# A change to a kernel

A Trainium2 kernel in raw Bass. Each change is traced through the code before it is run; then its result is given, and at the end why.

## The inputs

From the reference program:

~~~python
D_MODEL = 2048
BATCH = 1
SEQ = 256
DEPTH = 1
CHUNK = 64
Q_BLOCK = 128
SB_HEADS = 8
SB_HEAD_DIM = 128
D_SB = SB_HEADS * SB_HEAD_DIM
D_CONV = D_MODEL // 2
CONV_WIDTH = 31
D_FF = 4 * D_MODEL
EPS = 1e-6
IN_SPLITS = (D_SB, D_SB, D_SB, D_CONV, D_CONV, D_MODEL, D_MODEL)
D_IN = sum(IN_SPLITS)
MEM_LEN = 256
RMS_EPS = 1e-6
DN_HEAD_DIM = 128
DN_WIDTH = D_MODEL // 2
DN_HEADS = DN_WIDTH // DN_HEAD_DIM
DN_CONV = 4
DN_CHUNK = 64
RW_HEAD_DIM = 64
RW_WIDTH = D_MODEL - DN_WIDTH
RW_HEADS = RW_WIDTH // RW_HEAD_DIM
RW_DECAY_LORA = 64
RW_AAA_LORA = 64
RW_GATE_LORA = 128
RW_GN_EPS = 64e-5
DN_COLS = 4 * DN_WIDTH + 2 * DN_HEADS
RW_COLS = 3 * RW_WIDTH + RW_DECAY_LORA + RW_AAA_LORA + RW_GATE_LORA
IN_COLS = DN_COLS + RW_COLS
XA_HEADS = 4
XA_HEAD_DIM = 128
XA_WIDTH = XA_HEADS * XA_HEAD_DIM
FFN_HIDDEN = 4 * D_MODEL
_drawn_inputs = setup_inputs
def setup_inputs(seed=0):
    out = dict(first_inputs(seed))
    for name, value in second_inputs(seed + 1).items():
        if name != "x":
            out[name + "_2"] = value
    return out
def setup_inputs(seed=0):
    import zlib
    import numpy as np
    out = dict(_drawn_inputs(seed))
    spreads = {}
    factors = {'g_conv_ln': 3.865,
     'b_conv_ln': 4.654,
     'g_post_mix': 3.362,
     'g_pre_mlp': 3.772,
     'g_post_mlp': 4.06,
     'mix_norm_w_2': 4.854,
     'dn_norm_w_2': 64.0,
     'rw_w2_2': 64.0,
     'rw_a0_2': 5.393,
     'rw_a2_2': 5.964,
     'rw_k_k_2': 64.0,
     'rw_k_a_2': 8.0,
     'rw_ln_w_2': 175.908,
     'rw_ln_b_2': 200.0,
     'xa_norm_w_2': 42.911,
     'mem_norm_w_2': 43.053,
     'ffn_norm_w_2': 35.328,
     'final_norm_w_2': 21.082}
    for name, (base, spread) in spreads.items():
        noise = np.random.default_rng([zlib.crc32(name.encode()), seed]).standard_normal(out[name].shape)
        drawn = base * np.exp(spread * noise) if base else spread * noise
        out[name] = jnp.asarray(drawn.astype(out[name].dtype))
    for name, factor in factors.items():
        out[name] = (out[name] * factor).astype(out[name].dtype)
    return out
~~~

## The kernel

This version passes the check below. Parts that the changes do not touch are left out, as marked.

~~~python
from contextlib import ExitStack
import numpy as np
import concourse.bass as bass
from concourse import mybir
F32 = mybir.dt.float32
F32R = mybir.dt.float32r
ALU = mybir.AluOpType
ACT = mybir.ActivationFunctionType
AX = mybir.AxisListType
P = 128
T = 256
D = 2048
# ... lines 13 to 28 left out
    at, out = 0, {}
# ... lines 30 to 47 left out
    before = (i[:, None] < i[None, :]).astype(np.float32)
# ... lines 49 to 65 left out
        self.k0, self.x_from, self.bias, self.tiles, self.norm = k0, x_from, bias, tiles, norm
# ... lines 67 to 91 left out
    def at(self, name, r=0):
        return r * len(self.names) + self.names.index(name) + 1
    def done(self, ins, name, r=0):
# ... lines 95 to 103 left out
def build_program(nc, a, out):
    plan = Plan()
    ctx = ExitStack()
    with ctx:
        base = 16640
        top = [base]
        def at(name, shape, dt, offset=None):
            size = 4 * int(np.prod(shape[1:]))
            if offset is None:
                offset = top[0]
                top[0] += (size + 31) // 32 * 32
            return nc.alloc_sbuf_tensor_at(name, shape, dt, offset=offset)
        def sem(name):
            return ctx.enter_context(nc.semaphore(name))
# ... lines 118 to 144 left out
        p4 = ctx.enter_context(nc.psum_tensor("p4", [P, 4, 512], F32))
        ps = [p4[:, n] for n in range(4)]
# ... lines 147 to 203 left out
        def run_blocks(eng, n, unroll, body, after=None, each=None):
            whole = n // unroll
            if after is None and each is None and whole > 1:
                with eng.Fori(0, whole) as i:
                    for v in range(unroll):
                        body(i, v)
            else:
                for t in range(whole * unroll):
# ... lines 212 to 214 left out
            for v in range(n - whole * unroll):
                body(whole, v)
                if after:
                    after(whole * unroll + v)
        def wide(slab):
            return slab.rearrange("p (a b) n -> p a (b n)", b=2)
        def load_weights(sp, g, part=0):
# ... lines 222 to 234 left out
            def block(i, v):
                first = sp.snap(g.n0 + (i * g.unroll + v) * g.bw) if not isinstance(i, int) else g.n0 + (i * g.unroll + v) * g.bw
                for j in range(g.groups):
# ... lines 238 to 240 left out
                    sp.dma_start(wide(raw[:, slot]) if g.tokens else raw[:, slot],
                                 w[:, k:k + g.kg, bass.ds(first, g.bw)]).then_inc(raw_in[slot], 16)
# ... lines 243 to 248 left out
        def split_lo_one(dve, g, j):
            slot, turn, s = g.slab(0, 0, j)
            dve.wait_ge(hi_ready, s + 1)
            nc.vector.tensor_tensor(lo[:, slot], raw[:, slot], hi[:, slot].bitcast(F32), ALU.subtract).then_inc(lo_ready, 1)
# ... lines 253 to 260 left out
        def take_half(act, g, i, v):
# ... lines 262 to 269 left out
            else:
                for t in range(2):
                    c = g.bias + 2 * (i * g.unroll + v) + t
                    ins = nc.scalar.activation(half[:, t], pg[:, par, t, T:2 * T], ACT.Identity,
                                               bias=vec[:, bass.ds(c, 1)])
                ins.then_inc(half_out, 1)
        def gemm_act(act, g, after=None, follows=None, each=None, left=0, after_first=False):
# ... lines 277 to 288 left out
        def split_lo(dve, g, i, v, each=None, left=0):
            for j in range(g.groups - left):
# ... lines 291 to 293 left out
                nc.vector.tensor_tensor(lo[:, slot, :, wide_], raw[:, slot, :, wide_], hi[:, slot, :, wide_].bitcast(F32),
                                        ALU.subtract).then_inc(lo_ready, 1)
                if each:
                    each()
        def evacuate(dve, g, i, v):
# ... lines 299 to 301 left out
            if g.tokens:
                dve.wait_ge(slab_used, g.slab(i, v, g.groups - 1)[2] + 1 + RING)
                place = into[:, :, bass.ds(2 * t, 2), off:off + BW]
# ... lines 305 to 307 left out
                elif g.last and isinstance(t, int) and t == g.blocks - 1:
                    for tt, out_of in enumerate((acc_first, evacuated)):
                        nc.vector.tensor_tensor(place[:, tt], place[:, tt], sums[:, tt], ALU.add).then_inc(out_of, 1)
# ... lines 311 to 314 left out
            place = into[:, bass.ds(tile + 2 * t, g.tiles), off:off + T]
# ... lines 316 to 362 left out
            rest = into[:, bass.ds(tile + 2 * t, 2), T:2 * T]
            nc.vector.tensor_tensor(rest, sq[:, :, :], place.bitcast(F32), ALU.subtract).then_inc(evacuated, 1)
        def gemm_dve(dve, g, after=None, follows=None, each=None, left=0, ahead=None):
# ... lines 366 to 395 left out
        def gemm_pe(pe, g, after=None, x_tiles=None, of=None, each=None, begun=0):
# ... lines 397 to 458 left out
        def first_dve(dve, j):
            for k in range(4 * j, 4 * j + 4):
                dve.wait_ge(first_hi, k + 1)
                nc.vector.scalar_tensor_tensor(out=xb[:, k, T:2 * T], in0=resid[:, k], scalar=v1("g_pre_mix", k),
                                               in1=xb[:, k, 0:T].bitcast(F32), op0=ALU.mult,
                                               op1=ALU.subtract).then_inc(x_ready, 1)
# ... lines 465 to 475 left out
        def norm_root(act, n):
# ... lines 477 to 480 left out
            act_link(nc.scalar.activation(rs[:, :], ps[0][:, 0:T], ACT.Ln, scale=1.0 / D, bias=EPS))
# ... lines 482 to 506 left out
        def mem_dve(dve, k):
            dve.wait_ge(mem_hi, k + 1)
            nc.vector.scalar_tensor_tensor(out=xb[:, k, T:2 * T], in0=work[:, MEM + k, PAD:COLS], scalar=v2("mem_norm_w_2", k),
                                           in1=xb[:, k, 0:T].bitcast(F32), op0=ALU.mult,
                                           op1=ALU.subtract).then_inc(x_ready, 1)
        def mem_root_act(act):
            rs_mem = work[:, MEM_RS, PAD:COLS]
            act.wait_ge(mem_sum, DT + 1)
            act_link(nc.scalar.activation(rs_mem, ps[1][:, 0:T], ACT.Ln, scale=1.0 / D, bias=EPS))
            nc.scalar.activation(rs_mem, rs_mem, ACT.Exp, scale=-0.5).then_inc(mem_rs, 1)
        def mem_total(pe):
            pe.wait_ge(mem_sum, DT)
            nc.tensor.matmul(ps[1][:, 0:T], lhsT=const("ones"), rhs=work[:, MEM_SUM, PAD:COLS], start=True,
# ... lines 520 to 534 left out
        def norm_total(pe, n):
            pe.wait_ge(norm_used, DT * (n + 1))
            nc.tensor.matmul(ps[0][:, 0:T], lhsT=const("ones"), rhs=sq_sum[:, :], start=True, stop=True).then_inc(norm_sum, 1)
        xm = small[:, 120:136]
        token_tot, token_std, token_inv = small[:, 128:130], small[:, 136:138], small[:, 138:140]
        def warm(n):
            for _ in range(n):
                nc.tensor.matmul(ps[3][:, 0:T], lhsT=const("ones"), rhs=cst[:, 0:2], start=True, stop=True)
# ... lines 543 to 573 left out
        turned_bank = lambda q: p4[:, 2 * (q % 2):2 * (q % 2) + 2, :]
# ... lines 575 to 651 left out
        def gained_dve(dve, m, gain, k):
            dve.wait_ge(norm_hi, DT * m + k + 1)
            nc.vector.scalar_tensor_tensor(out=xa[:, k, T:2 * T], in0=resid[:, k], scalar=gain(k),
                                           in1=xa[:, k, 0:T].bitcast(F32), op0=ALU.mult,
                                           op1=ALU.subtract).then_inc(x_ready, 1)
# ... lines 657 to 663 left out
        def norm_pe(pe, n, k0=0, k1=DT):
            for k in range(k0, k1):
                pe.wait_ge(norm_sq, DT * n + k + 1)
                ins = nc.tensor.matmul(ps[0][:, 0:T], lhsT=const("ones"), rhs=sq[:, k % 2],
# ... lines 668 to 671 left out
        def norm_split_dve(dve, m, x, src, off, tile0, gain, x_tiles, tmp=half, k0=0, k1=DT):
            for k in range(k0, k1 + 1):
# ... lines 674 to 679 left out
                if k > k0:
                    dve.wait_ge(norm_hi, DT * m + k)
                    nc.vector.tensor_tensor(x[:, k - 1, T:2 * T], tmp[:, (k - 1) % 2],
                                            x[:, k - 1, 0:T].bitcast(F32), ALU.subtract).then_inc(x_ready, 1)
# ... lines 684 to 779 left out
        both = lambda name: const(name)[:, None, :].to_broadcast([P, 2, P])
        def att_pe(pe, m):
            h = m // 2
            if m % 2 == 0 and h > 0:
# ... lines 784 to 786 left out
                nc.tensor.matmul(ps[3][:, 0:P], lhsT=vt[:, 0], rhs=la[:, 0:P], start=True, stop=True)
                nc.tensor.matmul(ps[3][:, P:T], lhsT=vt[:, 0], rhs=la[:, P:T], start=True, stop=False)
                nc.tensor.matmul(ps[3][:, P:T], lhsT=vt[:, 1], rhs=la[:, T:3 * P], start=False,
# ... lines 790 to 792 left out
            if m % 2 == 0:
# ... lines 794 to 799 left out
                nc.tensor.matmul(ps[0][:, 0:T], lhsT=k[:, 0:P], rhs=q, start=True, stop=True)
                nc.tensor.matmul(ps[0][:, T:3 * P], lhsT=k[:, P:T], rhs=q[:, P:T], start=True,
                                 stop=True).then_inc(att_z, 1)
                nc.tensor.transpose(ps[2][:, 0:P], v[:, 0:P], const("ident"))
                nc.tensor.transpose(ps[2][:, P:T], v[:, P:T], const("ident")).then_inc(att_vp, 1)
            else:
                pe.wait_ge(att_sp, h + 1)
                nc.tensor.matmul(diag(ps[1][:, 0:3 * P]), lhsT=const("upto"), rhs=diag(la), start=True, stop=True)
                nc.tensor.matmul(ps[1][:, P:T], lhsT=const("upto"), rhs=la[:, P:T], start=True, stop=False)
                nc.tensor.matmul(ps[1][:, P:T], lhsT=const("ones"), rhs=la[:, T:3 * P], start=False,
                                 stop=True).then_inc(att_s, 1)
        def att_act(act, m):
            h = m // 2
            if m % 2 == 0 and h > 0:
                act.wait_ge(att_o, h)
                nc.scalar.activation(xb[:, h - 1, 0:T], ps[3][:, 0:T], ACT.Copy).then_inc(att_hi, 1)
            if h >= SB_H:
                return
            if m % 2 == 0:
# ... lines 819 to 821 left out
                nc.scalar.activation(vt[:, :, :], ps[2][:, 0:T].rearrange("p (a b) -> p a b", a=2),
# ... lines 823 to 830 left out
        def att_dve(dve, m):
            h = m // 2
            if m % 2 == 0 and h > 0:
                dve.wait_ge(att_hi, h)
                nc.vector.tensor_tensor(xb[:, h - 1, T:2 * T], ps[3][:, 0:T], xb[:, h - 1, 0:T].bitcast(F32),
                                        ALU.subtract).then_inc(att_lo, 1)
            if h >= SB_H:
                return
            if m % 2 == 0:
# ... lines 840 to 842 left out
                nc.vector.tensor_scalar(zs[:, :], ps[0][:, 0:3 * P], SB_D ** -0.5, None, ALU.mult).then_inc(att_zs, 1)
# ... lines 844 to 846 left out
                nc.vector.tensor_tensor(diag(la), diag(la), both("before"), ALU.mult).then_inc(att_sp, 1)
            else:
                dve.wait_ge(att_s, h + 1)
                dve_link(nc.vector.tensor_tensor(zs[:, :], zs[:, :], ps[1][:, 0:3 * P], ALU.subtract))
# ... lines 851 to 854 left out
        def ln_sum_pe(pe, c0, c1):
            pe.wait_ge(conv_done, 1)
            pe.wait_ge(att_zs, SB_H)
            for c in range(c0, c1):
                ins = nc.tensor.matmul(ps[0][:, 0:T], lhsT=const("ones"), rhs=work[:, TY + c, PAD:COLS],
# ... lines 860 to 862 left out
        def ln_pe(pe, m):
            if m == 2:
                pe.wait_ge(ln_sq, 1)
                for c in range(8):
                    ins = nc.tensor.matmul(ps[1][:, 0:T], lhsT=const("ones"), rhs=work[:, 16 + c, PAD:COLS],
                                           start=(c == 0), stop=(c == 7))
                ins.then_inc(ln_var, 1)
        def ln_act(act, m):
# ... lines 871 to 873 left out
            if m == 2:
                act.wait_ge(ln_var, 1)
                act_link(nc.scalar.activation(rs[:, :], ps[1][:, 0:T], ACT.Ln, scale=1.0 / CV, bias=EPS))
# ... lines 877 to 886 left out
        def ln_mid_dve(dve):
            dve.wait_ge(ln_sum, 1)
            nc.vector.scalar_tensor_tensor(out=conv_y, in0=ps[0][:, None, 0:T].to_broadcast([P, 8, T]),
                                           scalar=-1.0 / CV, in1=conv_y, op0=ALU.mult, op1=ALU.add).then_inc(ln_mid, 1)
        def ln_dve(dve, m):
# ... lines 892 to 905 left out
            if m == 6:
                dve.wait_ge(ln_hi, 1)
                nc.vector.tensor_tensor(xb[:, 8:16, T:2 * T], conv_y, xb[:, 8:16, 0:T].bitcast(F32),
                                        ALU.subtract).then_inc(x_ready, 16)
# ... lines 910 to 918 left out
        def merge_dve(dve, m):
            if m >= 1:
                dve.wait_ge(merged_hi, m)
                nc.vector.tensor_tensor(pair(xa, m - 1, T, 2 * T), pair(gates(TGS), m - 1),
                                        pair(xa, m - 1).bitcast(F32), ALU.subtract).then_inc(x_ready, 2)
            if m < 8:
                dve.wait_ge(evacuated, g_cvo.b0 + m + 3)
                nc.vector.tensor_tensor(pair(gates(TGS), m), pair(gates(TGS), m), pair(gates(TGC), m),
                                        ALU.add).then_inc(merged, 1)
        def last_slab(g):
            return g.s0 + g.blocks * g.groups - 1
        def blocks_out(eng, g):
            eng.wait_ge(evacuated, g.b0 + g.blocks + 2)
        def v2(name, i=0):
            c = NV1 + V2[name] + i
            return vec[:, c:c + 1]
        w2in = a["w_in_2"]
        DQ, DK, DV, DZ, RR, RK, RV, RL, RG, GA, GB = 0, 8, 16, 24, 32, 40, 48, 56, 57, 58, 59
        g_dn = Gemm(plan, "dn", w2in, D, 0, 1024, xa, "normed", (work, DQ, PAD), norm=4)
        g_gab = Gemm(plan, "gab", w2in, D, 4096, BW, xa, "normed", (work, GA, PAD), tiles=1, norm=4)
        g_vz = Gemm(plan, "dn vz", w2in, D, 1024, 3072, xa, "normed", (work, DK, PAD), norm=4)
        g_rl = Gemm(plan, "rw lora", w2in, D, 4112 + 3072, BW, xa, "normed", (work, RL, PAD), norm=4)
        g_rk = Gemm(plan, "rw k", w2in, D, 4112 + 1024, 1024, xa, "normed", (work, RK, PAD), norm=4)
        g_rr = Gemm(plan, "rw r", w2in, D, 4112, 1024, xa, "normed", (work, RR, PAD), norm=4)
        g_rv = Gemm(plan, "rw v", w2in, D, 4112 + 2048, 1024, xa, "normed", (work, RV, PAD), norm=4)
        g_oa = Gemm(plan, "w_out dn", a["w_out_2"], D // 2, 0, D, xb, "add", (resid, 0, 0))
        g_ob = Gemm(plan, "w_out rw", a["w_out_2"], D // 2, 0, D, xb, "add", (resid, 0, 0), x_from=8, k0=D // 2)
        g_xq = Gemm(plan, "xa_q", a["xa_wq_2"], D, 0, 512, xa, "normed", (work, 8, PAD), norm=5, single=range(2))
        g_xo = Gemm(plan, "xa_o", a["xa_wo_2"], 512, 0, D, xb, "add", (resid, 0, 0), single=range(8))
        ff2 = []
        for p in range(FF_PIECES):
            ff2 += [Gemm(plan, f"w1_{p}", a["ffn_w1_2"], D, p * D, D, xa, "relu2", (xb, 0, 0), norm=6),
                    Gemm(plan, f"w2_{p}", a["ffn_w2_2"], D, 0, D, xb, "tokens add", (acc, 0, PAD), k0=p * D)]
        def over(name, shape, region, byte):
            start = {"xa": xa_at, "xb": xb_at, "work": work_at}[region]
            return at(name, shape, F32, start + byte)
        masks = over("masks", [P, LEVELS, HALF], "work", 60 * COLS * 4)
        dnc = over("dnc", [P, 24, T], "xb", 0)
        slot = lambda name, n: over(name, [P, 8, P], "xb", 4096 * n)
        dn_at_, dn_n, dn_e, dn_v = (slot(f"dn_{x}", n) for n, x in ((0, "attn"), (1, "n"), (6, "e"), (7, "v")))
        dn_xx = over("dn_xx", [P, 2, 2, 4, HALF], "xb", 4096 * 2)
        dn_xt = slot("dn_xt", 3)
        dn_nm, dn_tt = (over(f"dn_{x}", [P, 8, HALF], "xb", 4096 * n) for n, x in ((4, "nm"), (5, "tt")))
        dn_eq = over("dn_eq", [P, 4, P], "xb", 4096 * 2)
        dn_v0 = over("dn_v0", [P, 4, P], "xb", 4096 * 6)
        dn_s1 = over("dn_s1", [P, 4, P], "xb", 4096 * 6 + 2048)
        dn_v1 = over("dn_v1", [P, 4, P], "xb", 4096 * 5)
        dn_k0 = sq[:, :, :].rearrange("p a (b c) -> p (a b) c", b=2)
        dn_sq = over("dn_sq", [P, 8, T], "xb", 0)
        dn_rr = over("dn_rr", [P, 8, T], "xb", 8192)
        dn_s8 = sq_sum
        shift_d = at("shift_d", [P, 2, T], F32)
        gt, gc, eg, nbeg = small[:, 0:32], small[:, 32:48], small[:, 48:64], small[:, 64:80]
        ea, rw_mid, fac, omka = small[:, 80:81], small[:, 81:97], small[:, 97:105], small[:, 105:113]
        al = small[0:2 * DN_H, 113:115]
        rw_c = over("rw_c", [P, 16, P + 1], "work", 8 * COLS * 4)
        rw_ep = over("rw_ep", [P, 16, P + 1], "work", 0)
        rw_em = over("rw_em", [P, 16, P + 1], "work", 16 * COLS * 4)
        rw_d = over("rw_d", [P, 8, T], "work", 24 * COLS * 4)
        rw_bn = rw_d
        rw_kf = over("rw_kf", [P, 8, T], "work", 0)
        rw_vt = over("rw_vt", [P, 8, 2, P], "work", 8 * COLS * 4)
        rw_bt = over("rw_bt", [P, 8, P], "work", 16 * COLS * 4)
        rw_kt = over("rw_kt", [P, 8, P], "work", 16 * COLS * 4 + 4096)
        rw_tt = over("rw_tt", [P, 8, HALF], "work", GA * COLS * 4)
        rw_kk = over("rw_kk", [P, 8, T], "xb", 16384)
        rw_a = over("rw_a", [P, 8, T], "xb", 16384 + 8192)
        rw_lw = [over("rw_lw0", [P, 512], "xb", 18432), over("rw_lw1", [P, 512], "xb", 22528)]
        rw_nm = [over(f"rw_nm{c}", [P, 8, HALF], "xa", 2048 * c) for c in range(2)]
        rw_rh = over("rw_rh", [P, 4, RW_D], "xa", 4096)
        rw_sa = [over(f"rw_sa{c}", [P, 4, RW_D], "xa", 5120 + 1024 * c) for c in range(2)]
        rw_st = over("rw_st", [P, 2, RW_D], "xa", 7168)
        rw_xx = over("rw_xx", [P, 2, 2, 4, HALF], "xa", 8192)
        rw_xt = over("rw_xt", [P, 8, P], "xa", 12288)
        rw_mat = {n: over("rw_" + n, [P, 8, P], "xa", 16384 + 4096 * i) for i, n in enumerate(("ba", "ka", "br", "kr"))}
        rw_g2 = over("rw_g2", [P, 1024], "xa", 20480)
        xs = over("xs", [P, 8, T], "work", 16 * COLS * 4)
        xp = over("xp", [P, 8, T], "work", 16 * COLS * 4 + 8192)
        xv = over("xv", [P, 4, 2, P], "work", 16 * COLS * 4 + 16384)
        inv_pe = [x + s_ for l in range(LEVELS) for x in ([f"t{l}", f"u{l}"] if l else ["t0"]) for s_ in "ab"]
        inv_dve = ["m0a", "m0b", "m1a", "u0a", "m1b", "u0b"]
        for l in range(1, LEVELS):
            inv_dve += ([f"m{l + 1}a", f"m{l + 1}b"] if l + 2 < LEVELS else []) + [f"u{l}a", f"u{l}b"]
        inv_act = [f"t{l}{s_}" for l in range(1, LEVELS) for s_ in "ab"] + ["xt"]
# ... lines 1003 to 1009 stand in the diff
            for l in range(LEVELS):
                for s_, (n, four) in FOUR.items():
                    if l < last:
                        (S.first if not l else S.pool or S.dve).wait(pe, f"m{l}{s_}", r)
                    if l:
                        S.dve.wait(pe, f"u{l - 1}{s_}", r)
                    for m in range(4):
                        if l == last:
                            ins = nc.tensor.matmul(half4(2 * n)[LOW, m], lhsT=upper[:, 4 * n + m], rhs=xx[LOW, n, 0, m],
                                                   start=True, stop=True)
                            continue
                        for h, o in swapped:
                            if l:
                                ins = nc.tensor.matmul(half4(2 * n)[o, m], lhsT=nm[l % len(nm)][h, 4 * n + m], rhs=xx[h, n, 0, m],
                                                       start=True, stop=True)
                            else:
                                ins = nc.tensor.matmul(half4(2 * n)[h, m], lhsT=nm[0][h, 4 * n + m], rhs=const("ident")[h, h],
                                                       start=True, stop=True)
                    S.pe.done(ins, f"t{l}{s_}", r)
                yield
                if not l:
                    continue
                for s_, (n, four) in FOUR.items():
# ... lines 1033 to 1047 stand in the diff
            yield
            for l in range(1, LEVELS):
                h = slice(0, P) if l + 1 < LEVELS else LOW
                for s_, (n, four) in FOUR.items():
                    S.pe.wait(act, f"t{l}{s_}", r)
                    if l > 1:
                        S.pe.wait(act, f"u{l - 1}{s_}", r)
                    S.act.done(nc.scalar.activation(tt[h, four], half4(2 * n)[h], ACT.Copy), f"t{l}{s_}", r)
                if l + 1 == LEVELS:
                    S.dve.wait(act, f"u{l - 1}b", r)
                    for h, o in swapped:
                        ins = nc.scalar.activation(xt[h, :, h].rearrange("p (n m) c -> p n m c", n=2), xx[o, :, 1], ACT.Copy)
                    S.act.done(ins, "xt", r)
                yield
                yield
        mask = lambda l: masks[:, l, None, :].to_broadcast([P, 4, HALF])
        eye = masks[:, LEVELS - 1, None, :].to_broadcast([P, 4, HALF])
        def inverse_m0_dve(S, r, n_, nm):
            for s_, (n, four) in FOUR.items():
                S.first.done(nc.vector.tensor_tensor(nm[0][:, four], n_[:, four, LOW], mask(0), ALU.mult), f"m0{s_}", r)
        def inverse_x0_dve(dve, S, r, nm, xx):
            S.first.wait(dve, "m0b", r)
            for h, o in swapped:
                ins = nc.vector.tensor_tensor(xx[o, :, 1], masks[h, LEVELS - 1, None, None, :].to_broadcast([HALF, 2, 4, HALF]),
                                              nm[0][h].rearrange("p (n m) c -> p n m c", n=2), ALU.subtract)
            dve_link(ins)
        def inverse_first_dve(dve, S, r, xx):
            for s_, (n, four) in FOUR.items():
                S.pe.wait(dve, f"t0{s_}", r)
                S.dve.done(nc.vector.tensor_tensor(xx[:, n, 0], eye, half4(2 * n), ALU.subtract), f"u0{s_}", r)
        def inverse_dve(dve, S, r, n_, nm, xx, xt, begun=False):
            last = LEVELS - 1
            if begun:
                yield
            for l in range(1 if begun else 0, LEVELS):
                for s_, (n, four) in FOUR.items():
                    S.pe.wait(dve, f"t{l}{s_}", r)
                    if l + 1 < last and not S.pool:
                        S.dve.done(nc.vector.tensor_tensor(nm[0][:, four], n_[:, four, LOW], mask(l + 1), ALU.mult),
                                   f"m{l + 1}{s_}", r)
                    if not l:
                        S.dve.done(nc.vector.tensor_tensor(xx[:, n, 0], eye, half4(2 * n), ALU.subtract), f"u0{s_}", r)
                yield
                if not l:
                    continue
                for s_, (n, four) in FOUR.items():
# ... lines 1094 to 1102 stand in the diff
            def __init__(self, name, pe, dve, act, pool=None):
                self.pool = Steps(sem(f"{name}_pool"), pool) if pool else None
                self.pe, self.dve, self.act = (Steps(sem(f"{name}_{e}"), x) for e, x in
                                               (("pe", pe), ("dve", dve), ("act", act)))
                self.first = self.dve
        all4 = p4[:, :, :].rearrange("p a (b c) -> p (a b) c", b=2)
        dn_tap, dn_acc, dn_sig, dn_silu = [sem("dn_" + n) for n in ("tap", "acc", "sig", "silu")]
        z_sig, z_done = sem("z_sig"), sem("z_done")
        dn_block = lambda m: g_dn.b0 + m if m < g_dn.blocks else g_vz.b0 + m - g_dn.blocks
        conv_at = lambda m: {10: 22, 11: 18}.get(m, 2 * m)
        def silu_dve(dve, m):
            pair = slice(2 * m, 2 * m + 2)
            dve.wait_ge(dn_sig, m + 1)
            nc.vector.tensor_tensor(work[:, pair, PAD:COLS], work[:, pair, PAD:COLS],
                                    dnc[:, conv_at(m):conv_at(m) + 2], ALU.mult).then_inc(dn_silu, 1)
        def conv_dve(dve, m):
            dve.wait_ge(dn_tap, m + 1)
            for j in range(1, 4):
                for c in (2 * m, 2 * m + 1):
                    acc = dnc[:, conv_at(m) + c % 2]
                    x = work[:, c, PAD - 3 + j:PAD - 3 + j + T]
                    ins = nc.vector.scalar_tensor_tensor(out=acc, in0=x, scalar=v2("dn_conv_w_2", 24 * j + c),
                                                         in1=acc, op0=ALU.mult, op1=ALU.add)
                    if j < 3:
                        seq["dve"] += 1
                        ins.then_inc(dve_seq, 1)
                if j < 3:
                    dve.wait_ge(dve_seq, seq["dve"])
            ins.then_inc(dn_acc, 1)
        def tap_act(act, m):
            act.wait_ge(evacuated, dn_block(m) + 3)
            if m == 11:
                act.wait_ge(dn_silu, 10)
            for c in (2 * m, 2 * m + 1):
                ins = nc.scalar.activation(dnc[:, conv_at(m) + c % 2], work[:, c, PAD - 3:PAD - 3 + T], ACT.Copy,
                                           scale=v2("dn_conv_w_2", c))
            ins.then_inc(dn_tap, 1)
        def conv_act(act, m):
            act.wait_ge(dn_acc, m + 1)
            pair = slice(2 * m, 2 * m + 2)
            nc.scalar.activation(work[:, pair, PAD:COLS], dnc[:, conv_at(m):conv_at(m) + 2], ACT.Sigmoid).then_inc(dn_sig, 1)
        z_pair = lambda v: work[:, DZ + 2 * v:DZ + 2 * v + 2, PAD:COLS]
        def z_act(act, v):
            act.wait_ge(evacuated, dn_block(12 + v) + 3)
            if v:
                act.wait_ge(z_done, v)
            nc.scalar.activation(shift_d[:, :, :], z_pair(v), ACT.Sigmoid).then_inc(z_sig, 1)
        def z_dve(dve, v):
            dve.wait_ge(z_sig, v + 1)
            nc.vector.tensor_tensor(z_pair(v), z_pair(v), shift_d[:, :, :], ALU.mult).then_inc(z_done, 1)
        def vz_dve(dve, v):
            if 1 <= v <= 8:
                silu_dve(dve, 3 + v)
            if v < 8:
                conv_dve(dve, 4 + v)
            if v >= 9:
                z_dve(dve, v - 9)
        def vz_act(act, v):
            if 1 <= v <= 8:
                conv_act(act, 3 + v)
            if v in (2, 3, 4):
                l2_square(act, v - 2)
            if v < 8:
                tap_act(act, 4 + v)
            if v == 4:
                l2_square(act, 3)
            if v >= 9:
                z_act(act, v - 9)
        L2 = Trio("l2", ["sum"], ["done"], ["sq0", "sq1", "ln", "root"])
        GT = Trio("gates2", ["t", "gc"], ["dt", "soft", "g", "t", "gc", "nbeg"], ["beta", "ln", "ea", "eg"])
        l2_rn = work[:, RV:RV + 8, PAD:COLS]
        l2_sq = lambda h: work[:, RR + 2 * h:RR + 2 * h + 2, PAD:COLS]
        def l2_square(act, pair):
            act.wait_ge(dn_silu, pair + 5)
            for h in (2 * pair, 2 * pair + 1):
                ins = nc.scalar.activation(l2_sq(h), work[:, DQ + h:DQ + h + 9:8, PAD:COLS], ACT.Square)
            L2.act.done(ins, f"sq{pair % 2}", pair // 2)
        def l2_sum(pe, b):
            L2.act.wait(pe, "sq1", b)
            for n in range(4):
                ins = nc.tensor.matmul(ps[n].rearrange("p (a b) -> p a b", a=2), lhsT=const("ones"), rhs=l2_sq(4 * b + n),
# ... lines 1184 to 1201 left out
        def gates_act(act):
# ... lines 1203 to 1212 left out
            GT.act.done(nc.scalar.activation(eg, ps[3][:, 0:16], ACT.Exp), "eg")
# ... lines 1214 to 1220 left out
        def gates_dve(dve):
# ... lines 1222 to 1232 left out
            turned = ps[2][:, 0:80].rearrange("p (n x) -> p n x", n=2)[:, :, 0:32].rearrange("p n (c h) -> p n c h", c=2)
# ... lines 1234 to 1237 left out
            GT.dve.done(nc.vector.tensor_copy(gc, ps[3][:, 0:16]), "gc")
# ... lines 1239 to 1244 left out
        def gates_pe(pe):
# ... lines 1246 to 1248 left out
            for c in range(2):
                for n, x in enumerate((s8, gb)):
                    o = 32 * n + 16 * c
                    ins = nc.tensor.transpose(ps[2][:, o:o + 16], x[:, c * P:(c + 1) * P],
# ... lines 1253 to 1256 left out
            GT.pe.done(nc.tensor.matmul(ps[3][:, 0:16], lhsT=const("incl"), rhs=gt[:, 0:16], start=True, stop=True), "gc")
# ... lines 1258 to 1268 left out
        quad = lambda n: p4[:, n:n + 2, :].rearrange("p a (b c) -> p (a b) c", b=4)
# ... lines 1270 to 1272 left out
        def dn_pe(pe, r):
            H = 4 * r
            q2 = lambda base, n: p4[:, base + n // 4, (n % 4) * P:(n % 4 + 1) * P]
# ... lines 1276 to 1311 left out
            yield from inverse_pe(pe, DN, r, dn_n[LOW, :, HIGH], [dn_nm], dn_xx, dn_tt)
            DN.act.wait(pe, "xt", r)
# ... lines 1314 to 1334 left out
            for hh in range(4):
                o = lambda c: p4[:, hh // 2, (hh % 2) * T + c * P:(hh % 2) * T + (c + 1) * P]
# ... lines 1337 to 1341 left out
        def dn_act(act, r):
# ... lines 1343 to 1366 left out
            four = lambda n: ps[n].rearrange("p (b c) -> p b c", b=4)
            for name, bank, to in (("v0", 0, dn_v0), ("s1", 1, dn_s1), ("v1", 3, dn_v1)):
                DN.pe.wait(act, name, r)
                DN.act.done(nc.scalar.activation(to[:, :, :], four(bank), ACT.Copy), name, r)
# ... lines 1371 to 1374 left out
        def dn_dve(dve, r):
            H = 4 * r
            if not r:
                dve_link(nc.vector.memset(dn_xt[HIGH, :, LOW], 0.0))
# ... lines 1379 to 1387 left out
            nc.vector.tensor_tensor(dn_n[LOW], dn_n[LOW], quad(2)[LOW], ALU.mult)
            DN.dve.done(nc.vector.tensor_tensor(dn_n[HIGH, :, LOW], dn_n[HIGH, :, HIGH], quad(2)[HIGH, :, HIGH], ALU.mult),
# ... lines 1390 to 1416 left out
            DN.dve.done(nc.vector.tensor_copy(work[:, DQ + H:DQ + H + 4, PAD:COLS],
                                              p4[:, 0:2, :].rearrange("p a (b c) -> p (a b) c", b=2)), "o", r)
# ... lines 1419 to 1452 left out
        def dn_lo_dve(dve):
            DF.act.wait(dve, "hi")
            DF.dve.done(nc.vector.tensor_tensor(xb[:, 0:8, T:2 * T], dn_o, xb[:, 0:8, 0:T].bitcast(F32), ALU.subtract), "lo")
# ... lines 1456 to 1478 left out
        def shift_dve(dve, g, first, shifted, m):
            dve.wait_ge(evacuated, g.b0 + m + 3)
            t0 = first + 2 * m
            dve_link(nc.vector.tensor_tensor(shift_d[:, :, :], work[:, t0:t0 + 2, PAD - 1:COLS - 1],
                                             work[:, t0:t0 + 2, PAD:COLS], ALU.subtract))
# ... lines 1484 to 1499 left out
        def rwp_pe(pe):
# ... lines 1501 to 1523 left out
            for n, src in enumerate((rw_a, rw_k)):
                for j in range(8):
                    ins = nc.tensor.transpose(p4[:, 2 * n + j // 4, (j % 4) * P:(j % 4 + 1) * P], src[:, j, 0:P],
# ... lines 1527 to 1585 left out
        def rwp_dve(dve):
# ... lines 1587 to 1601 left out
            RP.dve.done(nc.vector.tensor_tensor(rw_c[:, :, :], rw_c[:, :, :], rw_mid[:, :, None].to_broadcast([P, 16, P + 1]),
                                                ALU.subtract), "sc")
# ... lines 1604 to 1644 left out
        rw_up = [x[LOW].rearrange("p a (b c) -> p (a b) c", c=HALF) for x in (sq, half)]
# ... lines 1646 to 1655 left out
        def mat(pe, i, r):
            name, left, right = MATS[i]
            for hh, c in by_half:
                n, j, hb = unit(hh, c), 2 * r + hh // 2, 64 * (hh % 2)
                L, R = left[hb:hb + 64, j, c * P:(c + 1) * P], right[hb:hb + 64, j, c * P:(c + 1) * P]
                bank = mat_banks(i)[:, n // 4] if i or r else p4[:, 2 + n // 4]
# ... lines 1662 to 1669 left out
        halves = (LOW, HIGH)
# ... lines 1671 to 1690 left out
        def tail_pe(pe, r):
            br = rw_mat["br"]
            RW.act.wait(pe, "xt", r)
# ... lines 1694 to 1782 left out
        def ba_act(act, r, upper):
            ba, q = rw_mat["ba"], pgq(1) if r else quad(2)
            if not upper:
# ... lines 1786 to 1789 left out
                RM.act.done(nc.scalar.activation(ba[:, :, LOW], q[:, :, LOW], ACT.Copy), "ba", r)
            else:
                if r >= 2:
                    RW.pe.wait(act, f"t{LEVELS - 1}b", r - 2)
                RM.act.done(nc.scalar.activation(rw_up[r % 2], q[LOW, :, HIGH], ACT.Copy), "up", r)
# ... lines 1795 to 1842 left out
        def rw_dve(dve, r):
            masked = lambda name: (lambda o, i, p_, c_: nc.vector.tensor_tensor(
                o, i, const(name)[p_, None, c_].to_broadcast([64, 8, c_.stop - c_.start]), ALU.mult))
            if r:
                RW.act.wait(dve, "xt", r - 1)
# ... lines 1848 to 1867 left out
        def rw_pool(pool, r):
            if not r:
                pool.wait_ge(slab_used, last_slab(g_rv) + RING)
                for z in (rw_mat["ka"], rw_xt):
                    ins = nc.gpsimd.memset(z[HIGH, :, LOW], 0.0)
# ... lines 1873 to 1875 left out
            for l in range(1, LEVELS - 1):
                if l == 2 and not r:
                    RW.pool.wait(pool, "m1b", r)
                    pool.wait_ge(slab_used, last_slab(g_rv) + 1 + RING)
                    for m in ("br", "kr"):
                        ins = nc.gpsimd.memset(rw_mat[m][HIGH, :, LOW], 0.0)
                    ins.then_inc(zeroed, 1)
                    pool.wait_ge(zeroed, 2)
                for s_, (n, four) in FOUR.items():
# ... lines 1885 to 1890 left out
                    RW.pool.done(nc.gpsimd.tensor_tensor(rw_nm[l % 2][:, four], rw_mat["ba"][:, four, LOW], mask(l),
# ... lines 1892 to 1923 left out
        def rwn_dve(dve):
# ... lines 1925 to 1944 left out
            RN.dve.done(nc.vector.tensor_tensor(xb[:, 8:16, T:2 * T], rw_r, xb[:, 8:16, 0:T].bitcast(F32), ALU.subtract),
# ... lines 1946 to 1949 left out
        four = lambda q: slice(4 * q, 4 * q + 4)
        two = lambda h: slice(2 * h, 2 * h + 2)
# ... lines 1952 to 1960 left out
        def values_pe(pe):
            for n in range(8):
                ins = nc.tensor.transpose(p4[:, 2 + n // 4, (n % 4) * P:(n % 4 + 1) * P], chunk(4 + n // 2, n % 2),
# ... lines 1964 to 2045 left out
        def xat_max(dve, q):
            XA_.pe.wait(dve, f"s{q}")
            dve_link(nc.vector.tensor_reduce(xm[:, four(q)], all4[:, four(q)], AX.X, ALU.max))
            XA_.dve.done(nc.vector.tensor_scalar(xm[:, four(q)], xm[:, four(q)], -XA_D ** -0.5, None, ALU.mult), f"nmax{q}")
# ... lines 2050 to 2058 left out
        def xat_lo(dve, h):
            XA_.act.wait(dve, f"hi{h}")
            XA_.dve.done(nc.vector.tensor_tensor(xb[:, h, T:2 * T], xo_psum(h), xb[:, h, 0:T].bitcast(F32),
                                                 ALU.subtract), f"lo{h}")
# ... lines 2063 to 2255 left out
        def _(dve):
# ... lines 2257 to 2264 left out
            def first_norm():
                yield from fold_steps(dve, 0, 0)
                yield from skip(11)
                for k in range(DT + 2):
                    if k >= 2:
                        dve.wait_ge(norm_hi, k - 1)
                        nc.vector.tensor_tensor(xa[:, k - 2, T:2 * T], x_tmp[:, k % 2], xa[:, k - 2, 0:T].bitcast(F32),
                                                ALU.subtract).then_inc(x_ready, 1)
# ... lines 2273 to 2406 left out
        def _(pe):
# ... lines 2408 to 2413 left out
            for _ in range(11):
                nc.tensor.matmul(ps[3][:, 0:T], lhsT=half[:, 0, 0:P], rhs=half[:, 1], start=True, stop=True)
# ... lines 2416 to 2506 left out
~~~

## The check

Each version is built for the chip and then run in the instruction-level simulator with its race detector on. The run must end, and the outputs must be finite and agree with the reference within bounds. A version can fail by a data race, a semaphore race, a deadlock, NaN or inf, wrong values, a read of memory that it has not written, or a refusal by the build. The simulator fills memory that was never written with NaN and refuses most reads of bytes that still belong to an earlier tile.

## Change 1, to the kernel above

~~~diff
--- before.py
+++ after.py
@@ -1003,7 +1003,17 @@
         FOUR = {"a": (0, slice(0, 4)), "b": (1, slice(4, 8))}
         LOW, HIGH = slice(0, HALF), slice(HALF, P)
         half4 = lambda n: ps[n][:, 0:T].rearrange("p (b c) -> p b c", b=4)
-        pair4 = lambda n: p4[:, 2 * n:2 * n + 2, T:2 * T].rearrange("p x (b c) -> p x b c", b=4)
+        upper4 = lambda n: ps[2 * n][:, T:2 * T].rearrange("p (b c) -> p b c", b=4)
+        update = lambda n: p4[:, 2 * n:2 * n + 2, T:T + P].rearrange("p x (b c) -> p x b c", b=4)
+        def alternate(x, l, odd):
+            return x.rearrange("p (b e s) -> p b e s", e=2, s=1 << l)[:, :, odd]
+        def blocks_of(x, l):
+            return x.rearrange("p (b s) -> p b s", s=1 << l)
+        def both_alternate(xx, n, l):
+            run = 1 << l
+            whole = xx[:, n]
+            return bass.AP(tensor=whole.tensor, offset=whole.offset,
+                           ap=[[4 * T, P], [T + run, 2], [2 * run, T // (2 * run)], [1, run]])
         swapped = ((LOW, HIGH), (HIGH, LOW))
         def inverse_pe(pe, S, r, upper, nm, xx, tt):
             last = LEVELS - 1
@@ -1033,15 +1043,15 @@
                     S.act.wait(pe, f"t{l}{s_}", r)
                     for m in range(4):
                         if l == last:
-                            ins = nc.tensor.matmul(half4(2 * n + 1)[LOW, m], lhsT=tt[LOW, 4 * n + m], rhs=xx[LOW, n, 1, m],
+                            ins = nc.tensor.matmul(upper4(n)[LOW, m], lhsT=tt[LOW, 4 * n + m], rhs=xx[LOW, n, 1, m],
                                                    start=True, stop=True)
                             continue
                         for h, o in swapped:
-                            nc.tensor.matmul(pair4(n)[h, 0, m], lhsT=xx[o, n, 1, m], rhs=tt[o, 4 * n + m],
-                                             start=True, stop=True)
+                            nc.tensor.matmul(blocks_of(update(n)[h, 0, m], l), lhsT=xx[o, n, 1, m],
+                                             rhs=alternate(tt[o, 4 * n + m], l, 0), start=True, stop=True)
                         for h, o in swapped:
-                            ins = nc.tensor.matmul(pair4(n)[o, 1, m], lhsT=tt[o, 4 * n + m], rhs=xx[o, n, 1, m],
-                                                   start=True, stop=True)
+                            ins = nc.tensor.matmul(blocks_of(update(n)[o, 1, m], l), lhsT=tt[o, 4 * n + m],
+                                                   rhs=alternate(xx[o, n, 1, m], l, 1), start=True, stop=True)
                     S.pe.done(ins, f"u{l}{s_}", r)
                 yield
         def inverse_act(act, S, r, xx, tt, xt):
@@ -1094,9 +1104,11 @@
                     S.dve.wait(dve, f"u{l - 1}{s_}", r)
                     S.pe.wait(dve, f"u{l}{s_}", r)
                     if l < last:
-                        ins = nc.vector.tensor_tensor(xx[:, n], xx[:, n], pair4(n), ALU.subtract)
+                        x = both_alternate(xx, n, l)
+                        ins = nc.vector.tensor_tensor(x, x, update(n).rearrange("p x b (q s) -> p x (b q) s", s=1 << l),
+                                                      ALU.subtract)
                     else:
-                        ins = nc.vector.tensor_scalar(xt[LOW, four, HIGH], half4(2 * n + 1)[LOW], -1.0, None, ALU.mult)
+                        ins = nc.vector.tensor_scalar(xt[LOW, four, HIGH], upper4(n)[LOW], -1.0, None, ALU.mult)
                     S.dve.done(ins, f"u{l}{s_}", r)
                 yield
         class Trio:
~~~

### Trace

1. The diff, hunk by hunk.
- Hunk 1 removes `pair4` and adds `upper4` (bank 2n, columns 256:512), `update` (banks 2n and 2n+1, columns 256:384), `alternate`, `blocks_of` and the hand-built pattern `both_alternate`.
- Hunk 2, `inverse_pe`: the last-level matmul moves from `half4(2*n+1)` to `upper4(n)`. The update matmuls get a strided rhs and a 32-column output.
- Hunk 3, `inverse_dve`: the subtract covers only alternate blocks of `xx`. The last-level read moves to `upper4(n)`.
- No semaphore, wait or increment changes.

2. Shapes. With T=256, P=128 and HALF=64 (`LOW, HIGH = slice(0, HALF), slice(HALF, P)`), `update(n)` is [128, 2, 4, 32]. `update(n)[h, 0, m]` is [64, 32] and `blocks_of` makes it [64, 32/s, s]. `tt[o, 4n+m]` is [64, 64], and `alternate` gives [64, 64/(2s), s] = [64, 32/s, s], so output and rhs agree. The value of LEVELS is left out. Blocks of 1 doubling to 128 give LEVELS=7 and last=6, and `h = LOW` at the last level with `upper = dn_n[LOW, :, HIGH]` fits that count. The changed levels are then l=1..5. At l=1, s=2 gives [64, 16, 2]. At l=3, s=8 gives [64, 4, 8]. At l=5, s=32 gives [64, 1, 32]. Every level divides.

3. The pattern of `both_alternate`. `dn_xx` and `rw_xx` are [P, 2, 2, 4, 64], a row of 1024 elements = 4*T, so dim 0 `[4*T, P]` steps exactly one row. The Trainium skill, "SBUF — State Buffer", requires that of dim 0 and states that later dims run along the same partition. The later steps are 256+run, 2*run and 1, all below 1024. The offset is n*512. The highest element at l=5, n=1 is 512 + 288 + 3*64 + 31 = 1023, the last of the row. At l=1 it is 512 + 258 + 63*4 + 1 = 1023. There is no overrun. The counts are [128, 2, 128/run, run]. The PSUM side "p x (b q) s" gives 4*(32/s) = 128/s, which matches. b steps 32 and q steps s with count 32/s, so the merge is contiguous. There are three free dims and one PSUM input, and all operands start at partition 0.

4. Index mapping. For x=0, block j covers columns 2*run*j to 2*run*j+run, the even blocks. With 32/run blocks per m, j = m*(32/run)+q, the order of "(b q)". These are the `alternate(..., 0)` columns of slot 0. For x=1 the start is 256+run, the odd blocks of slot 1, matching `alternate(xx[o, n, 1, m], l, 1)`. Check at l=2, run=4, m=1, q=0: j=8, column 64 of slot 0 is m=1, column 0. In slot 1 it is m=1, column 4, the first odd block.

5. Are the skipped columns zero in the old update? Let A = xx[h, n, 0, m] and B = xx[o, n, 1, m]. At level 0, `u0` writes slot 0 = eye − nm0ᵀ (the matmul has `lhsT=nm[0][h]` and rhs ident). `inverse_x0_dve` writes `xx[o, :, 1]` = eye − nm0[h]. Hence B = Aᵀ, and both are block diagonal with block size s at level l. The t matmul gives tt[o] = Nᵀ·A with N = nm[h]. The old update of A was Bᵀ·tt = A·Nᵀ·A, and that of B was ttᵀ·B = Aᵀ·N·Aᵀ. The nonzero columns of A·Nᵀ·A are the blocks of N's nonzero rows, and those of the second product are N's nonzero column blocks. The change therefore needs N to be nonzero in even row blocks and odd column blocks, which is strictly upper.

6. Is N upper? The last level uses `lhsT=upper[:, 4n+m]` with `upper = dn_n[LOW, :, HIGH]` and `rw_up` = `q[LOW, :, HIGH]`: rows low, columns high, the upper block. Its result goes to `xt[LOW, four, HIGH]`, while `xt[HIGH, :, LOW]` is memset to 0. `xt[h, :, h]` is copied from `xx[o, :, 1]`, so B is upper, like N. `dn_n[HIGH, :, LOW]` receives the HIGH×HIGH diagonal block without a transpose. The construction of `masks` is left out. An upper N under a level-l mask joins an even row block with the next odd column block, so even columns for slot 0 and odd columns for slot 1 are the right choice. The kept columns are computed from the same operands as before.

7. Written before read in PSUM. In bank 2n, `h` runs over LOW and HIGH and m over 0..3, filling 128 partitions × columns 256:384. In bank 2n+1, `o` does the same. The subtract reads exactly those bytes after `S.pe.wait(dve, f"u{l}{s_}", r)`. At the last level `upper4(n)[LOW, m]` fills partitions 0:64 × columns 256:512, and the read is `upper4(n)[LOW]`. Each matmul has `start=True, stop=True`, so cleared written-bits affect no accumulation.

8. Row tiles. The Trainium skill, "PSUM — Partial Sum Buffer", warns that different row tiles of one tiling mode collide when they write one bank × quadrant. In both update loops the operands sit at `o`. In the first loop, operands HIGH write output LOW and operands LOW write output HIGH in bank 2n, which are different quadrants. The second loop writes bank 2n+1, output `o` from operands `o`, again disjoint quadrants. Banks, partitions and issue order equal those of `pair4`; only the columns shrink.

9. The moved last-level write, bank 2n columns 256:512. Earlier readers of bank 2n are as follows.
- ACT copies `half4(2n)[LOW]` at t6. PE passes `S.act.wait(pe, f"t{l}{s_}", r)` before the write.
- DVE reads `update(n)` at u5. PE passes `S.dve.wait(pe, f"u{l - 1}{s_}", r)` before t6, which precedes the write on the same queue.
- For n=1, bank 2 has the same two waits under the suffix "b".
- The DVE read of `upper4(n)` waits on u6 of PE, which follows the ACT copy, so ACT and DVE never share the bank. The "xt" copy reads SBUF only.

10. Later writers of banks 0 and 2 after the last DVE read. That read used banks 1 and 3 before and now uses 0 and 2. After the inverse, `dn_pe` and `tail_pe` print `act.wait(pe, "xt", r)`. That step follows DVE u5b but not u6, so it does not by itself cover the moved read. `xt` is complete only when `u6a` and `u6b` write its LOW×HIGH block, so a PE matmul that consumes it needs those steps. The lines after the wait (1314 to 1334, 1694 to 1782) are left out, as is any work interleaved at the last `yield`. Whether a write to bank 0 or 2 precedes a wait on u6 cannot be read here. No printed line shows such a write.

11. SBUF ordering. The subtract touches a subset of the old `xx[:, n]` bytes under the same waits. PE reads `xx` and `tt` subsets after the same waits. All `xx` bytes are written at level 0. No allocation grows.

12. Weighing. Shapes, bounds and PSUM coverage all close on printed lines. The riskiest new access is the last-level use of bank 2n. Its write is closed by `S.act.wait(pe, f"t{l}{s_}", r)` and `S.dve.wait(pe, f"u{l - 1}{s_}", r)`, and its read by `S.pe.wait(dve, f"u{l}{s_}", r)`. The reuse of banks 0 and 2 afterwards stays a possible race in lines left out, with no printed fault. The forecast is a pass.

Verdict before the run: it passes the check (chance of passing: 70 in 100).

### Result

The version passed the check. It also gave the right result on a Trainium2 chip.

## Why change 1 passed

A near version failed with a data race:

~~~text
PsumBankConflict: PSUM bank conflict (core 0): PE WRITE(p4) and the earlier PE WRITE(p4) both use PSUM bank 4, partitions 64-95, and nothing orders them: the earlier instruction is PE instruction #8227 and engine PE is only synchronized with PE instructions through #8201. PSUM collision: two Tensor Engine matmuls from different row tiles (stationary operands at SBUF partitions 0 and 64, tiling mode 64x64) write the same PSUM bank quadrant (partitions 64-127 and 64-127) without ordering. The PE array runs different row tiles of one tiling mode concurrently; on trn2 this is NRT error 1004 (PSUM_COLLISION) at 4 or more fp32 columns per matmul and silently wrong sums at 1-2 columns.
[cut]
~~~

From that version to this one:

~~~diff
--- before.py
+++ after.py
@@ -1005,5 +1005,5 @@
         half4 = lambda n: ps[n][:, 0:T].rearrange("p (b c) -> p b c", b=4)
         upper4 = lambda n: ps[2 * n][:, T:2 * T].rearrange("p (b c) -> p b c", b=4)
-        update = lambda n: ps[2 * n][:, T:2 * T].rearrange("p (x b c) -> p x b c", x=2, b=4)
+        update = lambda n: p4[:, 2 * n:2 * n + 2, T:T + P].rearrange("p x (b c) -> p x b c", b=4)
         def alternate(x, l, odd):
             return x.rearrange("p (b e s) -> p b e s", e=2, s=1 << l)[:, :, odd]
~~~

The easiest place to break is the PSUM placement of the update matmuls. After narrowing, each half needs 4 × 32 = 128 columns, so both halves fit in 256 columns of one bank. The near version did that: `update = lambda n: ps[2 * n][:, T:2 * T]...x=2`. In the first loop, operands at `o` write output `h`; in the second, operands at `o` write output `o`. In one bank, partitions 64:128 are thus written by operands at SBUF partition 0 (first loop) and then by operands at partition 64 (second loop), with no wait between. The message reports this: "stationary operands at SBUF partitions 0 and 64 ... partitions 64-127 and 64-127"; the message gives instruction numbers only, but `update` is the one line that differs between the two versions, and the only PE writes it places are these matmuls.

The deciding rule comes from the message and agrees with the Trainium skill, "PSUM — Partial Sum Buffer": two row tiles of one tiling mode writing one bank × quadrant without ordering collide, even on disjoint columns.

The line that keeps this version right is `update = lambda n: p4[:, 2 * n:2 * n + 2, T:T + P]`. It puts x=0 in bank 2n and x=1 in bank 2n+1, as `pair4` did, so within one m each bank half comes from one row tile. The chip run gave the right result; no chip run of the near version is shown.

The trace in hindsight. Step 8 decided it: it applied the row-tile rule and saw the first loop in bank 2n, the second in bank 2n+1, with banks and partitions equal to those of `pair4`. It did not spell out that one shared bank would collide.

Step 2 inferred LEVELS=7 from the block doubling, since its value is left out. Step 6 rested on the left-out construction of `masks` and `dn_n`; the correct values in the simulator and on the chip settle the even/odd parity. Step 10 left open a later write to banks 0 and 2 before u6; the race detector reported none, which settles it for the check.

To carry over. When a change narrows the PSUM outputs of 64-row tiled matmuls so that two groups could share a bank, list for each bank × quadrant the SBUF start partition of every unordered writer; disjoint columns do not help if operands at partitions 0 and 64 write the same quadrant.
